# A change to a kernel

A Trainium2 kernel in raw Bass. Each change is traced through the code before it is run; then its result is given, and at the end why.

## The inputs

From the reference program:

~~~python
D_MODEL = 1024
BATCH = 1
SEQ = 256
DEPTH = 1
GRID_W = 64
CTX_LEN = 256
N_MIXERS = 2
N_HEADS = 16
HEAD_DIM = D_MODEL // N_HEADS
NA_MAX_ROWS = 8
NA_COLS = 16
POOL_SIZES = (2, 4, 8, 16)
N_POOL_GROUPS = len(POOL_SIZES)
POOL_GROUP_DIM = D_MODEL // N_POOL_GROUPS
N_EXPERTS = 32
TOP_K = 4
D_EXPERT = D_MODEL
SWIGLU_LIMIT = 7.0
SWIGLU_ALPHA = 1.702
RMS_EPS = 1e-6
N_ATTN_LAYERS = (DEPTH + N_MIXERS - 1) // N_MIXERS
N_POOL_LAYERS = DEPTH // N_MIXERS
kernel_name = 'hybrid_natten_pool_moe_dit'
_drawn_inputs = setup_inputs
def setup_inputs(seed: int = 0) -> dict:
    key = jax.random.key(seed)
    ks = jax.random.split(key, 20)
    f32 = jnp.float32
    D = D_MODEL
    nrm = lambda k, shape, s: jax.random.normal(k, shape, f32) * s
    return {
        'x': nrm(ks[0], (BATCH, SEQ, D), 1.0),
        'c': nrm(ks[1], (BATCH, D), 1.0),
        'ctx': nrm(ks[2], (BATCH, CTX_LEN, D), 1.0),
        'c_ctx': nrm(ks[3], (D,), 1.0),
        'ada_w': nrm(ks[4], (DEPTH, D, 6 * D), 0.5 * D ** -0.5),
        'ada_b': nrm(ks[5], (DEPTH, 6 * D), 0.02),
        'norm_g': 1.0 + nrm(ks[6], (DEPTH, 4, D), 0.05),
        'na_w_qkv': nrm(ks[7], (N_ATTN_LAYERS, D, 3 * D), D ** -0.5),
        'na_w_o': nrm(ks[8], (N_ATTN_LAYERS, D, D), D ** -0.5),
        'na_rpb': nrm(ks[9], (N_ATTN_LAYERS, N_HEADS, 2 * NA_MAX_ROWS - 1, 2 * NA_COLS - 1), 0.1),
        'pool_w': nrm(ks[10], (N_POOL_LAYERS, N_POOL_GROUPS, POOL_GROUP_DIM, POOL_GROUP_DIM), POOL_GROUP_DIM ** -0.5),
        'pool_b': nrm(ks[11], (N_POOL_LAYERS, N_POOL_GROUPS, POOL_GROUP_DIM), 0.02),
        'pool_scale': 1.0 + nrm(ks[12], (N_POOL_LAYERS, D), 0.1),
        'moe_w_router': nrm(ks[13], (DEPTH, D, N_EXPERTS), D ** -0.5),
        'moe_b_router': nrm(ks[14], (DEPTH, N_EXPERTS), 0.01),
        'moe_w_up': nrm(ks[15], (DEPTH, N_EXPERTS, D, 2 * D_EXPERT), D ** -0.5),
        'moe_b_up': nrm(ks[16], (DEPTH, N_EXPERTS, 2 * D_EXPERT), 0.02),
        'moe_w_down': nrm(ks[17], (DEPTH, N_EXPERTS, D_EXPERT, D), D_EXPERT ** -0.5),
        'moe_b_down': nrm(ks[18], (DEPTH, N_EXPERTS, D), 0.02),
    }
def setup_inputs(seed=0):
    import zlib
    import numpy as np
    out = dict(_drawn_inputs(seed))
    spreads = {}
    factors = {'na_rpb': 4.332, 'moe_b_up': 8.0, 'moe_b_down': 8.0, 'moe_b_router': 2.778}
    for name, (base, spread) in spreads.items():
        noise = np.random.default_rng([zlib.crc32(name.encode()), seed]).standard_normal(out[name].shape)
        drawn = base * np.exp(spread * noise) if base else spread * noise
        out[name] = __import__('jax').numpy.asarray(drawn.astype(out[name].dtype))
    for name, factor in factors.items():
        out[name] = (out[name] * factor).astype(out[name].dtype)
    return out
~~~

## The kernel

This version passes the check below. Parts that the changes do not touch are left out, as marked.

~~~python
from contextlib import ExitStack
import concourse.bass as bass
import numpy as np
from concourse import mybir
from concourse.alu_op_type import AluOpType as ALU
F32 = mybir.dt.float32
F32R = mybir.dt.float32r
BF16 = mybir.dt.bfloat16
I32 = mybir.dt.int32
ACT = mybir.ActivationFunctionType
AX = mybir.AxisListType
P = 128
D = 1024
TOK = 256
CTX = 256
KC = D // P
HEADS, HD = 16, 64
GRID_W, ROWS, WIN = 64, 4, 16
RPB_ROWS, RPB_COLS = 15, 31
E, TOPK = 32, 4
SLOTS = 64
TWICE = (6, 14, 22)
HALVES = (2, 4, 9, 11, 17, 19, 26, 28)
HALF_SLOTS = SLOTS // 2
SMALL_SHARE = TOK * TOPK * len(HALVES) // (E - 2)
MAX_EXTRA = SMALL_SHARE // (HALF_SLOTS + 1) + (TOK * TOPK - SMALL_SHARE) // (SLOTS + 1) + 1
SECOND = E - 1
FIXED_PLACES = E - 1
PLACE_OF = [p for p in range(FIXED_PLACES) for _ in range(2 if p in TWICE else 1)] + [FIXED_PLACES]
FIXED = len(PLACE_OF) - 1
NCOL = FIXED + 1 + MAX_EXTRA + 1
EPS = 1e-6
NEG = -1.0e30
NOT_A_LOGIT = -3.0e38
# ... lines 35 to 41 stand in the diff
def build(nc, x, c, ctx_in, c_ctx, ada_w, ada_b, norm_g, w_qkv, w_o, rpb, w_router, b_router,
          w_up, b_up, w_down, b_down, out):
    with ExitStack() as st:
# ... lines 45 to 51 left out
        pair = [st.enter_context(nc.psum_tensor(f"pair{i}", [P, 2, HALF], F32)) for i in range(4)]
        bank = [pair[i // 2][:, i % 2, :] for i in range(8)]
# ... lines 54 to 58 left out
        bias = tokens[:, :, :].rearrange("p a d -> p (a d)")[:, 0:BIAS_SLOTS * BIAS_ROWS * GRID_W].rearrange(
# ... lines 60 to 63 left out
        hT = hT_mem[:, :].rearrange("p (k t) -> p k t", k=KC)
# ... lines 65 to 69 left out
        q_mem = sb("q_mem", [P, KC * TOK])
        qT = q_mem[:, :].rearrange("p (k t) -> p k t", k=KC)
# ... lines 72 to 102 left out
        adab = sb("adab", [P, 3, HALF])
# ... lines 104 to 114 left out
        ident = sb("ident", [P, P])
        ones = sb("ones", [P, P])
        before = sb("before", [P, P])
# ... lines 118 to 123 left out
        condT = sb("condT", [P, KC, 32])
        gcol = sb("gcol", [P, 2 * KC])
        ada_rows = sb("ada_rows", [2 * KC, P])
        scol, hcol = sb("scol", [P, 4, 2, 2]), sb("hcol", [P, 4, 2, 2])
# ... lines 128 to 136 left out
        wr = sb("wr", [P, KC, E])
        br = sb("br", [P, E])
# ... lines 139 to 147 left out
        heavy, small_one, my_turn, twice, over, done = (tables[0:E, a:a + 1] for a in range(264, 270))
        middle_turn, heavy_lead, chosen_turn, upto, left, small_lead, at_half = (tables[0:E, a:a + 1] for a in range(272, 279))
# ... lines 150 to 155 left out
        zeros = sb("zeros", [1, P + HALF], BF16)
# ... lines 157 to 164 left out
        slot_in = [sem(f"slot_in{i}") for i in range(RING)]
        expert_in = [sem(f"expert_in{j}") for j in range(PER)]
        ring_free = sem("ring_free")
        split_step, x_split, ctx_high, ctx_split = sem("split_step"), sem("x_split"), sem("ctx_high"), sem("ctx_split")
        w_split, split_used = sem("w_split"), sem("split_used")
        in_g0, gcol_ready, cols_ready = sem("in_g0"), sem("gcol_ready"), sem("cols_ready")
        rowsT_done, mod_dve, mod_act = sem("rowsT_done"), sem("mod_dve"), sem("mod_act")
        in_c, in_adab, in_x, in_ctx = sem("in_c"), sem("in_adab"), sem("in_x"), sem("in_ctx")
        in_router, in_gain, in_res = sem("in_router"), sem("in_gain"), sem("in_res")
        in_bdown, in_bup, out_done = sem("in_bdown"), sem("in_bup"), sem("out_done")
        in_bias = [sem(f"in_bias{i}") for i in range(BIAS_SLOTS)]
        pool_step = sem("pool_step")
# ... lines 177 to 180 left out
        rows_ready, bc_done = sem("rows_ready"), sem("bc_done")
        bc_dve, bc_act = sem("bc_dve"), sem("bc_act")
        ssq_ready, ms_ready, rstd_ready = sem("ssq_ready"), sem("ms_ready"), sem("rstd_ready")
        mod_ready, tr_done, tr_act = sem("mod_ready"), sem("tr_done"), sem("tr_act")
        proj_done, proj_act, proj_dve = sem("proj_done"), sem("proj_act"), sem("proj_dve")
# ... lines 186 to 206 left out
        y_ready, y_split, slot_gates = sem("y_ready"), sem("y_split"), sem("slot_gates")
        lin_done, y_done = sem("lin_done"), sem("y_done")
        heavy_ready, heavy_counted, over_ready = sem("heavy_ready"), sem("heavy_counted"), sem("over_ready")
# ... lines 210 to 216 stand in the diff
            return (n + 8) % RING
        def tiles(b):
            rows = HALF_SLOTS if isinstance(b, int) and b < FIXED and PLACE_OF[b] in HALVES else SLOTS
            return P // rows, rows, D * rows // P
# ... lines 221 to 227 left out
                return late[:, :]
            return ring[:, 2 * i - 4:2 * i - 2, :].rearrange("p s n -> p (s n)")
        def proj_here(eng, i):
# ... lines 231 to 248 stand in the diff
            return ring[:, slot_of(n + i // 2), D * (i % 2):D * (i % 2) + D]
        def load_bias(eng, h):
            s = h % BIAS_SLOTS
            for half in range(2):
                first = (h * RPB_ROWS + 5 - half) * RPB_COLS + 15 - (GRID_W - 1)
                src = bass.AP(rpb.tensor, first, [[1, GRID_W], [RPB_COLS, BIAS_ROWS], [1, GRID_W]])
                dst = bias[64 * half:64 * half + 64, s, :]
                eng.dma_start(dst.rearrange("p (i c) -> p i c", i=BIAS_ROWS), src).then_inc(in_bias[s], 16)
        def number_of_blocks(eng):
# ... lines 258 to 264 stand in the diff
        BC_AT = [1, 3, 5, 7]
        ADA2_AT = 10
        block = st.enter_context(nc.Block())
# ... lines 268 to 288 stand in the diff
                src = source(n)
                dst = wchunk(n)
                if len(src.shape) == 3:
# ... lines 292 to 301 stand in the diff
                load_bias(sp, h)
            for n in range(ADA1, WO):
                load(n)
            for h in range(BIAS_SLOTS, HEADS):
                sp.wait_ge(bias_used, 2 * ((h - BIAS_SLOTS) // 2 + 1))
                load_bias(sp, h)
            for n in range(WO, EXP):
                load(n)
            up_2k = w_up[0].rearrange("e (j p k) n -> e j p (k n)", p=P, k=2)
            down_4k = w_down[0].rearrange("e (j p k) n -> e j p (k n)", p=P, k=4)
            def load_chunk(e, j, p):
                src = (up_2k[bass.ds(e, 1), j] if j < UPS else down_4k[bass.ds(e, 1), j - UPS])
                sp.dma_start(expert_chunk(p, j), src.rearrange("a p n -> (a p) n")).then_inc(expert_in[j], 16)
            def load_expert(e, p, chunks=range(PER)):
                for j in chunks:
                    sp.wait_ge(ring_free, EXP + PER * p + j - BUFS + 1)
                    sp.wait_ge(expert_in[j], 16 * p)
                    load_chunk(e, j, p)
            sp.wait_ge(ring_free, ADA2 + 1)
            sp.dma_start(bup, b_up[0]).then_inc(in_bup, 16)
            for j in range(3, PER):
                sp.wait_ge(ring_free, ADA2 + 2 * (j - 2) + 2)
                load_chunk(0, j, 0)
            sp.wait_ge(s_done, DUOS)
            load_chunk(0, 0, 0)
            sp.wait_ge(bias_used, DUOS)
            load_chunk(0, 1, 0)
            sp.wait_ge(bup_split, 1)
# ... lines 330 to 346 left out
            for t in range(2):
                for i in range(2):
                    h = slice(HALF * i, HALF * i + HALF)
                    sp.wait_ge(fin_ready, 2 * t + (i + 1))
                    sp.dma_start(out[0][P * t:P * t + P, h], tmp[:, t, h]).then_inc(out_done, 16)
            sp.wait_ge(out_done, 64)
        @block.gpsimd
        def _(pool):
            g = nc.gpsimd
            n = 0
            g.memset(ones[:, :], 1.0).then_inc(pool_step, 1)
            g.memset(ident[:, :], 0.0).then_inc(pool_step, 1)
# ... lines 359 to 362 left out
            pool.wait_ge(pool_step, 2)
# ... lines 364 to 371 left out
            g.affine_select(out=ident[:, :], in_=ident[:, :], compare_op=ALU.not_equal, fill=1.0, base=0,
# ... lines 373 to 375 left out
            def powers(k, cols):
                pool.wait_ge(ms_ready, k + 1)
                g.tensor_tensor(rstd[:, k, 0:cols], ms[:, k, 0:cols], neghalf[:, 0:1].to_broadcast([P, cols]),
                                ALU.pow).then_inc(rstd_ready, 1)
            powers(0, 2)
            powers(1, 2)
            pool.dma_start(wr[:, :, :], w_router[0].rearrange("(k p) e -> p k e", p=P)).then_inc(in_router, 16)
            pool.dma_start(br[:, :], b_router[0:1, :].to_broadcast([P, E])).then_inc(in_router, 16)
            pool.wait_ge(consts, 9)
            pool.wait_ge(rstd_ready, 2)
            for j in range(2):
                pool.wait_ge(pool_step, 2 + j)
                g.iota(qcol[64 * j:64 * j + 64, :], [[0, 1]], base=GRID_W - 1, channel_multiplier=-1,
                       allow_small_or_imprecise_dtypes=True).then_inc(pool_step, 1)
            pool.wait_ge(pool_step, 4)
            g.iota(wmask[:, :], [[1, GRID_W]], base=0, channel_multiplier=0,
                   allow_small_or_imprecise_dtypes=True).then_inc(pool_step, 1)
            pool.wait_ge(pool_step, 5)
            g.tensor_scalar(qcol[:, :], qcol[:, :], -float(WIN // 2), 0.0, ALU.add, ALU.max).then_inc(pool_step, 1)
            pool.wait_ge(pool_step, 6)
            g.tensor_scalar(qcol[:, :], qcol[:, :], float(GRID_W - WIN), 0.0, ALU.min, ALU.add).then_inc(pool_step, 1)
            pool.wait_ge(pool_step, 7)
            g.tensor_scalar(wmask[:, :], wmask[:, :], qcol[:, 0:1], None, ALU.subtract).then_inc(pool_step, 1)
            pool.wait_ge(pool_step, 8)
            g.tensor_scalar(wtmp[:, 0, :], wmask[:, :], 0.0, NEG, ALU.is_lt, ALU.mult).then_inc(pool_step, 1)
            g.tensor_scalar(wtmp[:, 1, :], wmask[:, :], float(WIN - 1), NEG, ALU.is_gt, ALU.mult).then_inc(pool_step, 1)
            pool.wait_ge(pool_step, 10)
            g.tensor_tensor(wmask[:, :], wtmp[:, 0, :], wtmp[:, 1, :], ALU.add).then_inc(pool_step, 1)
            pool.wait_ge(pool_step, 11)
            for j in range(4):
                pool.wait_ge(ctx_high, j + 1)
                g.tensor_tensor(hT_low[:, 2 * j:2 * j + 2, TOK:2 * TOK], hT[:, 2 * j:2 * j + 2, TOK:2 * TOK],
                                h_high[j][:, :, TOK:2 * TOK], ALU.subtract).then_inc(ctx_split, 1)
            def gain_row(i):
                if i == 1:
                    pool.wait_ge(split_used, 24)
                else:
                    pool.wait_ge(bc_dve, 2 * i - 2)
                pool.dma_start(gain, norm_g[0][i:i + 1, :].to_broadcast([P, D])).then_inc(in_gain, 16)
            def mask_bias(h):
# ... lines 416 to 418 left out
                g.tensor_tensor(rows8, rows8, wmask[:, :].unsqueeze(1).to_broadcast([P, BIAS_ROWS, GRID_W]),
                                ALU.add).then_inc(bias_ready, 1)
# ... lines 421 to 433 left out
            for k in range(2, 6):
                powers(k, 1)
            powers(6, 1)
            powers(7, 1)
        @block.scalar
        def _(sc):
            s = nc.scalar
            sc.dma_start(crow[0:KC, :], c.rearrange("a (k p) -> (a k) p", p=P)).then_inc(in_c, 16)
            sc.dma_start(crow[KC:2 * KC, :], c_ctx.rearrange("(k p) -> k p", p=P)).then_inc(in_c, 16)
            sc.dma_start(grow[0:KC, :], norm_g[0][0:1, :].rearrange("a (k p) -> (a k) p", p=P)).then_inc(in_g0, 16)
# ... lines 444 to 450 stand in the diff
            sc.wait_ge(cond_ready, 1)
# ... lines 452 to 478 stand in the diff
            def take_shift2(i):
                sc.wait_ge(bc_done, 2 + i + 1)
                s.activation(shift2[:, HALF * i:HALF * i + HALF], bank[7][:, :], ACT.Copy).then_inc(bc_act, 1)
            def softmax_exp(m):
# ... lines 483 to 485 left out
                for j in range(2):
                    s.activation(probs[2 * (m % 2) + j], pair[m % 2][:, j, :], ACT.Exp, bias=nmax[:, m % 2, j:j + 1],
                                 accum_out=psum_p[:, m % 2, j:j + 1]).then_inc(exp_ready, 1)
            def take_probsT(m):
                sc.wait_ge(pT_done, m + 1)
                if m >= 2:
                    sc.wait_ge(o_done, m - 1)
                a = 2 * (m % 2)
# ... lines 494 to 500 stand in the diff
                    sc.dma_start(ada_rows[k:k + 4, :], adab[row:row + 1, g, :].rearrange("a (m p) -> a m p", p=P)).then_inc(in_rows, 16)
            for m in range(DUOS):
# ... lines 503 to 507 left out
                if m - 2 in BC_AT[2:]:
                    take_shift2(BC_AT.index(m - 2) - 2)
# ... lines 510 to 512 left out
            def take_exp_gate(t):
                sc.wait_ge(exp_gate_in, t + 1)
                s.activation(small[:, 8 + t, :], small[:, t, :], ACT.Exp, bias=nmax[:, 0, t:t + 1]).then_inc(exp_gate, 1)
            def take_x1T(t, half):
                i = 2 * t + half
                sc.wait_ge(x1T_done, i + 1)
                s.activation(x1T[:, 4 * half:4 * half + 4, P * t:P * t + P], bank[i][:, :].rearrange("p (k t) -> p k t", k=4),
                             ACT.Copy).then_inc(x1T_ready, 1)
            def take_part_logit(t):
                sc.wait_ge(part_logit_done, t + 1)
                s.activation(part_logit[:, t, :], bank[4 + 2 * t][:, 0:P], ACT.Copy).then_inc(part_logit_ready, 1)
# ... lines 524 to 588 left out
        def _(ve):
# ... lines 590 to 599 left out
            ve.wait_ge(pool_step, 2)
# ... lines 601 to 603 left out
            def make_turns():
# ... lines 605 to 609 left out
                while b <= FIXED:
# ... lines 611 to 614 left out
                    else:
                        while end <= FIXED and turns[PLACE_OF[end]] - end == turns[PLACE_OF[b]] - b:
                            end += 1
                        d.tensor_scalar(turn[:, b:end], block_no[:, b:end], float(turns[PLACE_OF[b]] - b), None, ALU.add)
                    b = end
                d.tensor_scalar(number[:, :], pmod[0:E, :], 1.0, None, ALU.add)
                d.tensor_scalar(last_one[:, :], pmod[0:E, :], float(SECOND), None, ALU.is_equal)
                step(d.tensor_scalar(middle[:, :], pmod[0:E, :], float(SECOND), None, ALU.is_lt))
                for p in TWICE:
                    b = PLACE_OF.index(p) + 1
                    d.memset(turn_rank[:, b:b + 1], -float(SLOTS))
                step(d.scalar_tensor_tensor(middle[:, :], pmod[0:E, :], 0.0, middle[:, :], ALU.is_gt, ALU.mult))
# ... lines 627 to 633 stand in the diff
                for t in range(2 * part, 2 * part + 2):
# ... lines 635 to 663 stand in the diff
                h = hT[:, 2 * j:2 * j + 2, 0:TOK]
                step(d.tensor_copy(h_high[j][:, :, 0:TOK], h))
                d.tensor_tensor(hT_low[:, 2 * j:2 * j + 2, 0:TOK], h, h_high[j][:, :, 0:TOK], ALU.subtract).then_inc(x_split, 1)
            def high_ctx(j):
                ve.wait_ge(mod_dve, 4 + j + 1)
# ... lines 669 to 713 stand in the diff
                ve.wait_ge(bc_done, i + 1)
                h = slice(HALF * i, HALF * i + HALF)
                d.tensor_tensor(gate1[:, h], bank[7][:, :], gain[:, h], ALU.mult).then_inc(bc_dve, 1)
            def scores(m):
# ... lines 718 to 721 left out
                sl, b0 = pair[m % 2][:, :, 0:256], 2 * p % BIAS_SLOTS
                d.tensor_tensor(sl, sl, bias[:, b0:b0 + 2, 2 * GRID_W * (1 - t):2 * GRID_W * (1 - t) + 256], ALU.add).then_inc(bias_used, 1)
# ... lines 724 to 732 left out
            def take_o(p):
                ve.wait_ge(o_done, 2 * p + 2)
                d.tensor_copy(by_row(oT[:, p, :]), backwards(bank[6][:, 0:TOK])).then_inc(o_ready, 1)
# ... lines 736 to 937 left out
            def finish(t):
                ve.wait_ge(gated, t + 1)
                ve.wait_ge(rstd_ready, 7 + t)
                for i in range(2):
                    h = slice(HALF * i, HALF * i + HALF)
                    d.scalar_tensor_tensor(tmp[:, t, h], tmp[:, t, h], rstd[:, 6 + t, 0:1], x1[:, t, h],
                                           ALU.mult, ALU.add).then_inc(fin_ready, 1)
# ... lines 945 to 953 left out
        def _(pe):
            mm, tr = nc.tensor.matmul, nc.tensor.transpose
# ... lines 956 to 958 left out
            tr(bank[1][:, 2 * KC:4 * KC], grow, ident[0:2 * KC, 0:2 * KC])
            tr(bank[1][:, 0:2 * KC], csig, ident[0:2 * KC, 0:2 * KC]).then_inc(c_T, 1)
            pe.wait_ge(cond_ready, 2)
            def idle_products(dst, count):
                for _ in range(count):
                    mm(dst[:, 0:P], ident[:, :], ident[:, :], start=True, stop=True)
            def transpose_tokens(i):
# ... lines 966 to 1020 stand in the diff
                    elif k == KC - 1:
                        last.then_inc(proj_done, 1)
            def score(m):
# ... lines 1024 to 1026 left out
                for j in range(2):
                    p0 = HD * j
                    last = mm(pair[m % 2][:, j, :], qT[p0:p0 + HD, p, P * t:P * t + P], kT[p0:p0 + HD, p, :],
# ... lines 1030 to 1039 left out
            def mix(m):
# ... lines 1041 to 1044 left out
                for kc in range(4):
                    for j in range(2):
                        h = 2 * p + j
# ... lines 1048 to 1055 stand in the diff
            for m in range(DUOS):
                if m == ADA2_AT:
                    pe.wait_ge(bc_act, 2)
                    ada(2, 7)
                if m >= 1:
                    transpose_probs(m - 1)
                if m + 2 < DUOS:
                    score(m + 2)
# ... lines 1064 to 1070 stand in the diff
                    else:
                        pe.wait_ge(bc_act, 1)
                    broadcast(1, BC1[i:i + 1], [7])
                if m >= 2:
                    mix(m - 2)
# ... lines 1076 to 1082 stand in the diff
            pe.wait_ge(o_ready, HEADS // 2)
            for t in range(2):
                for i in range(2):
                    for k in range(KC):
                        if t == 0 and i == 0 and k % 2 == 0:
                            chunk_here(pe, WO + k // 2)
                        if t == 1 and i == 1 and k == 0:
                            pe.wait_ge(wr_ready, 1)
                        last = mm(bank[4 + 2 * t + i][:, :], oT[:, k, P * t:P * t + P],
                                  wpair(WO, k)[:, HALF * i:HALF * i + HALF], start=k == 0, stop=k == KC - 1)
                        if t == 1 and i == 1 and k % 2 == 1:
                            last.then_inc(ring_free, 1)
# ... lines 1095 to 1098 left out
            mm(bank[3][:, 0:E], ones[:, :], wr_sum, start=True, stop=True).then_inc(logit0_done, 1)
# ... lines 1100 to 1131 left out
            def gather(b, frees=False):
                parts, rows, cols = tiles(b)
# ... lines 1134 to 1141 left out
            def transpose_xe(b):
                pe.wait_ge(xe_ready, b + 1)
                for j in range(KC // tiles(b)[0]):
                    c0 = 2 * P * (j // 2) + j % 2
# ... lines 1146 to 1196 left out
            def block_step(b, p, is_first=False, is_again=False, is_last=True):
                parts, rows, cols = tiles(b)
                def up_out(half, n):
                    out_ = bank[half][rows * n:rows * n + rows, 0:cols]
                    return out_ if parts == 2 else out_.rearrange("p (c j) -> p c j", j=2)
                def up_columns(w, half, n):
                    c0 = D * half + HALF * (n if parts == 2 else n // 2)
# ... lines 1204 to 1284 left out
                for k in range(KC):
                    half, j = k // 4, k % 4
# ... lines 1287 to 1291 left out
                    for n in range(parts):
                        c0 = cols * n % HALF
# ... lines 1294 to 1328 left out
~~~

## The check

Each version is built for the chip and then run in the instruction-level simulator with its race detector on. The run must end, and the outputs must be finite and agree with the reference within bounds. A version can fail by a data race, a semaphore race, a deadlock, NaN or inf, wrong values, a read of memory that it has not written, or a refusal by the build. The simulator fills memory that was never written with NaN and refuses most reads of bytes that still belong to an earlier tile.

## Change 1, to the kernel above

~~~diff
--- before.py
+++ after.py
@@ -35,7 +35,11 @@
 LIMIT, ALPHA = 7.0, 1.702
 HALF = 512
 RING = 12
-ADA0, QK, VV, ADA1, ADA2, WO, EXP = 0, 8, 16, 20, 28, 36, 40
+ADA0, KK, VV, ADA1, ADA2, WO, EXP = 0, 12, 16, 20, 28, 36, 40
+QQ = (4, 9, 10, 11)
+ADA0_CHUNKS = ((0, 1, 2, 3), (5, 6, 7, 8))
+ADA0_FREED = (4, 9)
+Q_BANK = 4
 PER, UPS = 6, 4
 BUFS = 9
 BIAS_SLOTS, BIAS_ROWS = 10, 6
@@ -210,7 +214,8 @@
         part_done, acc_done = sem("part_done"), sem("acc_done")
         gated, fin_ready = sem("gated"), sem("fin_ready")
         def chunk_here(eng, n):
-            eng.wait_ge(slot_in[n % RING], 16 * (n // RING + 1))
+            twice = n % RING in ADA0_CHUNKS[0] + ADA0_CHUNKS[1]
+            eng.wait_ge(slot_in[n % RING], 16 * (n // RING + 1 + twice))
         def expert_chunk_here(eng, p, j):
             eng.wait_ge(expert_in[j], p * 16 + 16)
         def slot_of(n):
@@ -231,18 +236,25 @@
             if i % 8 == 7:
                 eng.wait_ge(split_used, i + 1)
             else:
-                eng.wait_ge(proj_done, i + 1 - i // 8)
+                eng.wait_ge(proj_done, KC // 2 + i - 8 + 1 - (i - 8) // 8)
+        def q_bank(b):
+            return bank[Q_BANK + b][:, :]
+        def step_chunk(s):
+            return (QQ[s // 2] if s < KC else KK + (s - KC) // 2)
         def step_columns(s):
-            what, k = s // KC, s % KC
-            if what < 2:
-                return slot_of(QK + k), slice(D * what, D * what + D)
-            return slot_of(VV + k // 2), slice(D * (k % 2), D * (k % 2) + D)
+            return slot_of(step_chunk(s)), slice(D * (s % 2), D * (s % 2) + D)
         def token_rows(src):
             return src[0].rearrange("(t p) d -> p t d", p=P)
         def by_row(t):
             return t.rearrange("p (r c) -> p r c", c=GRID_W)
         def backwards(t):
             return by_row(t)[:, :, ::-1]
+        def two_rows(b):
+            return by_row(q_mem[:, HALF * b:HALF * b + HALF])
+        def ada_row(k):
+            return 2 * (k // 4) + k % 2
+        def ada_group(k):
+            return k // 2 % 2
         def wchunk(n):
             return ring[:, slot_of(n), :]
         def wpair(n, i):
@@ -258,7 +270,7 @@
             eng.wait_ge(tables_ready, 1)
             return eng.value_load(total_i[0:1, 0:1], min_val=FIXED + 1, max_val=FIXED + 1 + MAX_EXTRA)
         LAST_BANKS = ((6, 7), (0, 1))
-        TR_BANK = [2 + i % 6 for i in range(8)]
+        TR_BANK = [2, 3, 4, 5, 2, 3, 2, 3]
         BC1 = [(0, 0), (0, 1), (0, 2), (0, 3)]
         DUOS = HEADS
         MASK_AT = [5 + i for i in range(HEADS - BIAS_SLOTS)]
@@ -268,21 +280,24 @@
         @block.sync
         def _(sp):
             ada_k = ada_w[0].rearrange("(k p) n -> k p n", p=P)
-            qkv_k = w_qkv[0].rearrange("(k p) n -> k p n", p=P)
-            v_2k = w_qkv[0].rearrange("(j k p) n -> j p k n", p=P, k=2)
+            qkv_2k = w_qkv[0].rearrange("(j k p) n -> j p k n", p=P, k=2)
             wo_2k = w_o[0].rearrange("(j k p) n -> j p k n", p=P, k=2)
             def source(n):
-                if n < QK:
-                    return ada_k[n - ADA0, :, 0:2048]
-                if n < VV:
-                    return qkv_k[n - QK, :, 0:2048]
+                if n in QQ:
+                    return qkv_2k[QQ.index(n), :, :, 0:D]
                 if n < ADA1:
-                    return v_2k[n - VV, :, :, 2048:3072]
+                    what = 1 + (n - KK) // 4
+                    return qkv_2k[(n - KK) % 4, :, :, D * what:D * what + D]
                 if n < ADA2:
                     return ada_k[n - ADA1, :, 2048:4096]
                 if n < WO:
                     return ada_k[n - ADA2, :, 4096:6144]
                 return wo_2k[n - WO, :, :, :]
+            def load_half_of_modulation(half, i):
+                n = ADA0_CHUNKS[half][i]
+                for k in range(2):
+                    src = ada_k[2 * i + k, :, 0:2 * D].rearrange("p (s c) -> p s c", s=2)[:, :, HALF * half:HALF * half + HALF]
+                    sp.dma_start(wpair(n, k).rearrange("p (s c) -> p s c", s=2), src).then_inc(slot_in[n % RING], 16)
             def load(n):
                 if n >= RING:
                     sp.wait_ge(ring_free, n - RING + 1)
@@ -292,10 +307,16 @@
                     dst = dst.rearrange("p (k n) -> p k n", k=2)
                 sp.dma_start(dst, src).then_inc(slot_in[n % RING], 16)
             sp.dma_start(tokens[:, 0:2, :], token_rows(x)).then_inc(in_x, 16)
-            for n in range(4):
-                load(n)
+            for i in range(4):
+                load_half_of_modulation(0, i)
+            load(QQ[0])
+            load(QQ[1])
+            for i in range(4):
+                load_half_of_modulation(1, i)
+            load(QQ[2])
             sp.dma_start(tokens[:, 2:4, :], token_rows(ctx_in)).then_inc(in_ctx, 16)
-            for n in range(4, ADA1):
+            load(QQ[3])
+            for n in range(KK, ADA1):
                 load(n)
             sp.wait_ge(tr_done, 8)
             for h in range(BIAS_SLOTS):
@@ -444,7 +465,12 @@
             sc.dma_start(grow[KC:2 * KC, :], norm_g[0][2:3, :].rearrange("a (k p) -> (a k) p", p=P)).then_inc(in_g0, 16)
             sc.wait_ge(adab_zero, 1)
             for r in range(2):
-                sc.dma_start(adab[r:r + 97:32, :, :], ada_b[0].rearrange("(g j n) -> j g n", g=3, j=4)).then_inc(in_adab, 16)
+                b0 = ada_b[0][0:2 * D].rearrange("(s x j n) -> s j x n", s=2, x=2, j=2)
+                for kind in range(2):
+                    at = r + 64 * kind
+                    sc.dma_start(adab[at:at + 33:32, 0, :].rearrange("j (x n) -> j x n", x=2), b0[kind]).then_inc(in_adab, 16)
+            for r in range(2):
+                sc.dma_start(adab[r:r + 97:32, 1:3, :], ada_b[0][2 * D:6 * D].rearrange("(g j n) -> j g n", g=2, j=4)).then_inc(in_adab, 16)
             sc.wait_ge(in_c, 32)
             s.activation(csig, crow, ACT.Sigmoid).then_inc(c_sig, 1)
             sc.wait_ge(c_T, 1)
@@ -452,27 +478,42 @@
             s.activation(gcol[:, :], bank[1][:, 2 * KC:4 * KC], ACT.Copy).then_inc(gcol_ready, 1)
             s.activation(condT[:, :, 0:2], bank[1][:, 0:2 * KC].rearrange("p (r k) -> p k r", r=2),
                          ACT.Copy).then_inc(cond_ready, 1)
-            for t in range(4):
-                sc.wait_ge(in_x if t < 2 else in_ctx, 16)
+            def squares(t):
                 s.activation(kT_mem[:, D * t:D * t + D], tokens[:, t, :], ACT.Square,
                              accum_out=ssq[:, t:t + 1]).then_inc(ssq_ready, 1)
-            for i in range(8):
+            def take_tokens(i):
                 sc.wait_ge(tr_done, i + 1)
                 t, k0 = i // 2, 4 * (i % 2)
                 s.activation(hT[:, k0:k0 + 4, P * t:P * t + P], bank[TR_BANK[i]][:, :].rearrange("p (k t) -> p k t", k=4),
                              ACT.Copy).then_inc(tr_act, 1)
+            def modulate_odd(part, chunks):
+                for k in chunks:
+                    h = hT[:, k, TOK * part:TOK * part + TOK]
+                    s.activation(h, h, ACT.Identity, bias=hcol[:, ada_row(k), ada_group(k), part:part + 1],
+                                 scale=scol[:, ada_row(k), ada_group(k), part:part + 1]).then_inc(mod_act, 1)
+            sc.wait_ge(in_x, 16)
+            squares(0)
+            squares(1)
+            for i in range(4):
+                take_tokens(i)
+            sc.wait_ge(tr_act, 4)
             sc.wait_ge(cols_ready, 4)
+            modulate_odd(0, (1, 3))
+            sc.wait_ge(cols_ready, 8)
+            modulate_odd(0, (5, 7))
+            sc.wait_ge(in_ctx, 16)
+            squares(2)
+            squares(3)
+            for i in range(4, 8):
+                take_tokens(i)
             sc.wait_ge(tr_act, 8)
-            for part in range(2):
-                for k in range(1, KC, 2):
-                    h = hT[:, k, TOK * part:TOK * part + TOK]
-                    s.activation(h, h, ACT.Identity, bias=hcol[:, k % 4, k // 4, part:part + 1],
-                                 scale=scol[:, k % 4, k // 4, part:part + 1]).then_inc(mod_act, 1)
-            for i in range(0, 24, 2):
+            modulate_odd(1, range(1, KC, 2))
+            for b in range(0, KC // 2, 2):
+                sc.wait_ge(proj_done, b + 1)
+                s.activation(two_rows(b), backwards(q_bank(b)), ACT.Copy, scale=HD ** -0.5).then_inc(proj_act, 1)
+            for i in range(8, 24, 2):
                 proj_here(sc, i)
-                if i < 8:
-                    s.activation(by_row(qT[:, i, :]), backwards(bank[i % 8][:, 0:TOK]), ACT.Copy, scale=HD ** -0.5).then_inc(proj_act, 1)
-                elif i < 16:
+                if i < 16:
                     s.activation(kT[:, i - 8, :], bank[i % 8][:, :], ACT.Copy).then_inc(proj_act, 1)
                 else:
                     s.activation(v[:, (i - 16) // 2, 0:HALF], bank[i % 8][:, :], ACT.Copy).then_inc(proj_act, 1)
@@ -494,7 +535,7 @@
                 s.activation(probsT[:, a:a + 2, :, :].rearrange("p u k t -> p (u k t)"),
                              pair[2][:, :, :].rearrange("p u c -> p (u c)"), ACT.Copy).then_inc(pT_ready, 1)
             def turn_rows(g, first_row):
-                sc.wait_ge(rows_ready, g + 1)
+                sc.wait_ge(rows_ready, g + 2)
                 for j in range(2):
                     row = first_row + 32 * j
                     k = KC * (g - 1) + 4 * j
@@ -627,7 +668,7 @@
             make_turns()
             def mean_squares(k, src, cols):
                 d.tensor_scalar(ms[:, k, 0:cols], src, 1.0 / D, EPS, ALU.mult, ALU.add).then_inc(ms_ready, 1)
-            for part in range(2):
+            def norm_tokens(part):
                 ve.wait_ge(ssq_ready, 2 * part + 2)
                 mean_squares(part, ssq[:, 2 * part:2 * part + 2], 2)
                 ve.wait_ge(rstd_ready, part + 1)
@@ -635,29 +676,30 @@
                     d.tensor_scalar(tokens[:, t, :], tokens[:, t, :], rstd[:, part, t % 2:t % 2 + 1], None,
                                     ALU.mult).then_inc(mod_ready, 1)
             def take_rows(g):
-                ve.wait_ge(ring_free, (ADA0, ADA1, ADA2)[g] + KC)
-                if g == 0:
-                    ve.wait_ge(in_adab, 32)
-                else:
-                    ve.wait_ge(rowsT_done if g == 1 else bc_done, (1, 4)[g - 1])
-                b = (0, 7, 7)[g]
+                ve.wait_ge(ring_free, (ADA1, ADA2)[g - 1] + KC)
+                ve.wait_ge(rowsT_done if g == 1 else bc_done, (2, 4)[g - 1])
                 rows = adab[:, g, :]
-                d.tensor_tensor(rows, bank[b][:, :], rows, ALU.add).then_inc(rows_ready, 1)
-            take_rows(0)
-            ve.wait_ge(gcol_ready, 1)
-            ve.wait_ge(rowsT_done, 1)
-            cols = bank[1][:, :].rearrange("p (m j s) -> p m j s", m=4, j=4)
-            gains = gcol[:, 0:KC].rearrange("p (j m) -> p m j", m=4)
-            for part in range(2):
-                d.scalar_tensor_tensor(scol[:, :, :, part], cols[:, :, 2:4, part], 1.0, gains, ALU.add, ALU.mult).then_inc(cols_ready, 1)
-                d.tensor_copy(hcol[:, :, :, part], cols[:, :, 0:2, part]).then_inc(cols_ready, 1)
-            ve.wait_ge(cols_ready, 4)
-            ve.wait_ge(tr_act, 8)
-            def modulate_even(part, chunks=range(0, KC, 2)):
+                d.tensor_tensor(rows, bank[7][:, :], rows, ALU.add).then_inc(rows_ready, 1)
+            def take_columns(half):
+                n = slice(TOK * half, TOK * half + TOK)
+                ve.wait_ge(ring_free, ADA0_FREED[half])
+                ve.wait_ge(in_adab, 96)
+                d.tensor_tensor(adab[:, 0, n], bank[0][:, n], adab[:, 0, n], ALU.add).then_inc(rows_ready, 1)
+                if half == 0:
+                    ve.wait_ge(gcol_ready, 1)
+                ve.wait_ge(rowsT_done, half + 1)
+                m = slice(2 * half, 2 * half + 2)
+                cols = bank[1][:, n].rearrange("p (m j s) -> p m j s", m=2, j=4)
+                gains = gcol[:, 4 * half:4 * half + 4].rearrange("p (j m) -> p m j", m=2)
+                for part in range(2):
+                    d.scalar_tensor_tensor(scol[:, m, :, part], cols[:, :, 2:4, part], 1.0, gains, ALU.add, ALU.mult).then_inc(cols_ready, 1)
+                    d.tensor_copy(hcol[:, m, :, part], cols[:, :, 0:2, part]).then_inc(cols_ready, 1)
+                ve.wait_ge(cols_ready, 4 * half + 4)
+            def modulate_even(part, chunks):
                 for k in chunks:
                     h = hT[:, k, TOK * part:TOK * part + TOK]
-                    d.tensor_scalar(h, h, scol[:, k % 4, k // 4, part:part + 1], hcol[:, k % 4, k // 4, part:part + 1],
-                                    ALU.mult, ALU.add).then_inc(mod_dve, 1)
+                    d.tensor_scalar(h, h, scol[:, ada_row(k), ada_group(k), part:part + 1],
+                                    hcol[:, ada_row(k), ada_group(k), part:part + 1], ALU.mult, ALU.add).then_inc(mod_dve, 1)
             def split_x(j):
                 ve.wait_ge(mod_dve, j + 1)
                 ve.wait_ge(mod_act, j + 1)
@@ -669,45 +711,58 @@
                 ve.wait_ge(mod_act, 4 + j + 1)
                 d.tensor_copy(h_high[j][:, :, TOK:2 * TOK], hT[:, 2 * j:2 * j + 2, TOK:2 * TOK]).then_inc(ctx_high, 1)
             def split_weights(s):
-                if s < 8:
-                    chunk_here(ve, QK + s)
-                elif s >= 16 and s % 2 == 0:
-                    chunk_here(ve, VV + (s - 16) // 2)
+                if s % 2 == 0:
+                    chunk_here(ve, step_chunk(s))
                 if s >= 2:
                     ve.wait_ge(split_used, s - 1)
                 slot, cols = step_columns(s)
                 w = ring[:, slot, cols]
                 step(d.tensor_copy(w_high[s % 2], w))
                 d.tensor_tensor(ring_low[:, slot, cols], w, w_high[s % 2], ALU.subtract).then_inc(w_split, 1)
+            def take_queries():
+                for b in range(1, KC // 2, 2):
+                    ve.wait_ge(proj_done, b + 1)
+                    d.tensor_scalar(two_rows(b), backwards(q_bank(b)), HD ** -0.5, None, ALU.mult).then_inc(proj_dve, 1)
             def take_projections(what):
                 for i in range(8 * what + 1, 8 * what + 8, 2):
                     proj_here(ve, i)
-                    if what == 0:
-                        d.tensor_scalar(by_row(qT[:, i, :]), backwards(bank[i % 8][:, 0:TOK]), HD ** -0.5, None, ALU.mult).then_inc(proj_dve, 1)
-                    elif what == 1:
+                    if what == 1:
                         d.tensor_copy(kT[:, i - 8, :], bank[i % 8][:, :]).then_inc(proj_dve, 1)
                     else:
                         d.tensor_copy(v[:, (i - 16) // 2, HALF:D], bank[i % 8][:, :]).then_inc(proj_dve, 1)
+            norm_tokens(0)
+            take_columns(0)
+            ve.wait_ge(tr_act, 4)
             modulate_even(0, (0, 2))
             split_x(0)
-            ve.wait_ge(pool_step, 11)
             split_weights(0)
             split_x(1)
             split_weights(1)
+            split_weights(2)
+            split_weights(3)
+            take_columns(1)
             modulate_even(0, (4, 6))
             split_x(2)
             split_x(3)
-            split_weights(2)
-            modulate_even(1)
-            split_weights(3)
-            for j in range(4):
+            split_weights(4)
+            split_weights(5)
+            ve.wait_ge(pool_step, 11)
+            norm_tokens(1)
+            split_weights(6)
+            split_weights(7)
+            ve.wait_ge(tr_act, 8)
+            modulate_even(1, range(0, KC, 2))
+            high_ctx(0)
+            split_weights(8)
+            for j in range(1, 4):
                 high_ctx(j)
-                split_weights(4 + j)
-            for what in range(1, 3):
-                split_weights(8 * what)
-                take_projections(what - 1)
-                for k in range(1, KC):
-                    split_weights(8 * what + k)
+            take_queries()
+            for k in range(1, KC):
+                split_weights(8 + k)
+            split_weights(16)
+            take_projections(1)
+            for k in range(1, KC):
+                split_weights(16 + k)
             take_projections(2)
             def make_gate1(i):
                 ve.wait_ge(in_gain, 16)
@@ -966,55 +1021,99 @@
                 t, k0 = i // 2, 4 * (i % 2)
                 pe.wait_ge(mod_ready, t + 1)
                 if i >= 6:
-                    pe.wait_ge(tr_act, i - 5)
+                    pe.wait_ge(tr_act, i - 1)
                 for j in range(4):
                     last = tr(bank[TR_BANK[i]][:, P * j:P * j + P], tokens[:, t, P * (k0 + j):P * (k0 + j) + P], ident[:, :])
                 last.then_inc(tr_done, 1)
             def ada(g, b):
                 for k in range(KC):
-                    n = (ADA0, ADA1, ADA2)[g] + k
+                    n = (ADA1, ADA2)[g - 1] + k
                     chunk_here(pe, n)
                     for j in range(4):
                         last = mm(bank[b][32 * j:32 * j + 32, :], condT[:, k, :], wchunk(n)[:, HALF * j:HALF * j + HALF],
                                   start=k == 0, stop=k == KC - 1)
                     last.then_inc(ring_free, 1)
-                    if g == 0:
-                        for i in {3: (0, 1), 4: (2, 3), 6: (4, 5), 7: (6, 7)}.get(k, ()):
-                            transpose_tokens(i)
+            def ada_half(half, pairs):
+                for i in pairs:
+                    n = ADA0_CHUNKS[half][i]
+                    chunk_here(pe, n)
+                    for k in (2 * i, 2 * i + 1):
+                        for j in range(4):
+                            c0 = D * (k % 2) + TOK * j
+                            last = mm(bank[0][32 * j:32 * j + 32, TOK * half:TOK * half + TOK], condT[:, k, :],
+                                      wchunk(n)[:, c0:c0 + TOK], start=k == 0, stop=k == KC - 1)
+                    last.then_inc(ring_free, 1)
+            def turn_columns(half):
+                pe.wait_ge(rows_ready, half + 1)
+                for m in (2 * half, 2 * half + 1):
+                    last = tr(bank[1][:, P * m:P * m + P], adab[:, 0, P * m:P * m + P], ident[:, :])
+                last.then_inc(rowsT_done, 1)
             def broadcast(g, jobs, banks):
                 for (r, j), b in zip(jobs, banks):
                     mm(bank[b][:, :], sel[32 * j:32 * j + 32, r, :], adab[32 * j:32 * j + 32, g, :],
                        start=True, stop=True).then_inc(bc_done, 1)
-            ada(0, 0)
-            pe.wait_ge(rows_ready, 1)
-            for m in range(4):
-                last = tr(bank[1][:, P * m:P * m + P], adab[:, 0, P * m:P * m + P], ident[:, :])
-            last.then_inc(rowsT_done, 1)
-            idle_products(bank[0], 16)
-            for s in range(24):
-                what, k = s // KC, s % KC
+            ada_half(0, (0, 1, 2))
+            for i in range(4):
+                transpose_tokens(i)
+            ada_half(0, (3,))
+            turn_columns(0)
+            idle_products(bank[0][:, TOK:HALF], 8)
+            def parts_of(s):
+                k = s % KC
                 pe.wait_ge(w_split, s + 1)
-                if what == 0:
+                if s < KC:
                     pe.wait_ge(x_split, k // 2 + 1)
-                elif what == 1:
+                elif s < 2 * KC:
                     pe.wait_ge(ctx_split, k // 2 + 1)
                 slot, cols = step_columns(s)
                 w_parts = ring_low[:, slot, cols], w_high[s % 2], w_high[s % 2]
                 h_parts = h_high[k // 2][:, k % 2, :], h_high[k // 2][:, k % 2, :], hT_low[:, k, :]
+                return list(enumerate(zip(w_parts, h_parts)))
+            def query_step(k, tiles=range(KC)):
+                parts = parts_of(k)
+                if k == 0:
+                    pe.wait_ge(tr_act, 4)
+                    for b in range(KC // 2):
+                        mm(q_bank(b), zeros[:, 0:P], zeros[:, P:P + HALF], start=True, stop=False)
+                for i in tiles:
+                    for part, (w, h) in parts:
+                        last = mm(q_bank(i // 2)[:, TOK * (i % 2):TOK * (i % 2) + TOK], w[:, P * i:P * i + P], h[:, 0:TOK],
+                                  start=False, stop=False)
+                        if part == 0 and i == KC - 1 and k % 2 == 1:
+                            last.then_inc(ring_free, 1)
+                    if i == KC - 1:
+                        last.then_inc(split_used, 1)
+                    if k == KC - 1 and i % 2 == 1:
+                        mm(q_bank(i // 2), zeros[:, 0:P], zeros[:, P:P + HALF], start=False, stop=True).then_inc(proj_done, 1)
+            for k in range(3):
+                query_step(k)
+            ada_half(1, range(4))
+            query_step(3, (0, 1))
+            turn_columns(1)
+            query_step(3, range(2, KC))
+            for k in range(4, 7):
+                query_step(k)
+            for i in range(4, 8):
+                transpose_tokens(i)
+            query_step(7)
+            for s in range(KC, 3 * KC):
+                what, k = s // KC, s % KC
+                parts = parts_of(s)
                 for i in range(8):
-                    n = 8 * what + i
-                    if what > 0 and k == 0:
-                        pe.wait_ge(proj_act if n % 2 == 0 else proj_dve, (n - 8) // 2 + 1)
-                    for part, (w, h) in enumerate(zip(w_parts, h_parts)):
-                        if what < 2:
-                            cols = TOK * (what + 1)
-                            out_, left, right = bank[i][:, 0:cols], w[:, P * i:P * i + P], h[:, 0:cols]
+                    if k == 0 and what == 1 and i >= Q_BANK:
+                        b = i - Q_BANK
+                        pe.wait_ge(proj_act if b % 2 == 0 else proj_dve, b // 2 + 1)
+                    elif k == 0 and what == 2:
+                        pe.wait_ge(proj_act if i % 2 == 0 else proj_dve, 2 + i // 2 + 1)
+                    for part, (w, h) in parts:
+                        if what == 1:
+                            out_, left, right = bank[i][:, :], w[:, P * i:P * i + P], h
                         else:
                             t, j = i // 2, i % 2
                             out_, left, right = bank[i][:, :], h[:, P * t:P * t + P], w[:, HALF * j:HALF * j + HALF]
                         last = mm(out_, left, right,
                                   start=k == 0 and part == 0, stop=k == KC - 1 and part == 2)
-                        if part == 0 and i == 7 and (what == 1 or (what == 2 and k % 2 == 1)):
+                        if part == 0 and i == 7 and k % 2 == 1:
                             last.then_inc(ring_free, 1)
                     if i == 7:
                         last.then_inc(split_used, 1)
@@ -1048,8 +1147,8 @@
                         last = mm(bank[6][HD * j:HD * j + HD, P * t:P * t + P], v[:, kc, HD * h:HD * h + HD],
                                   probsT[:, 2 * (m % 2) + j, kc, :], start=kc == 0, stop=kc == 3)
                 last.then_inc(o_done, 1)
-            pe.wait_ge(proj_act, 12)
-            pe.wait_ge(proj_dve, 12)
+            pe.wait_ge(proj_act, 10)
+            pe.wait_ge(proj_dve, 10)
             score(0)
             score(1)
             ada(1, 7)
@@ -1064,7 +1163,7 @@
                 if m in BC_AT:
                     i = BC_AT.index(m)
                     if i == 0:
-                        pe.wait_ge(rows_ready, 2)
+                        pe.wait_ge(rows_ready, 3)
                         pe.wait_ge(dve_step, 1)
                     elif i < 3:
                         pe.wait_ge(bc_dve, i)
@@ -1076,7 +1175,7 @@
             transpose_probs(DUOS - 1)
             mix(DUOS - 2)
             mix(DUOS - 1)
-            pe.wait_ge(rows_ready, 3)
+            pe.wait_ge(rows_ready, 4)
             broadcast(2, BC1, range(4))
             pe.wait_ge(in_rows, 64)
             tr(bank[7][:, 0:2 * KC], ada_rows[:, :], ident[0:2 * KC, 0:2 * KC]).then_inc(colsT_done, 1)
~~~

### Trace

1. The diff, in order.
- Constants: ADA0 chunks become (0..3) and (5..8), queries QQ=(4,9,10,11), KK=12, Q_BANK=4.
- `chunk_here`: one more 16 for the doubled slots.
- `proj_here`, `q_bank`, `step_chunk`, `two_rows`, `ada_row`, `ada_group`: new thresholds and indices. TR_BANK=[2,3,4,5,2,3,2,3].
- Sync: new sources, split modulation loads, new load order (slot_in, ring).
- Scalar: six `adab` DMAs (in_adab); squares, token copies and odd modulation split per part; queries taken per bank; `turn_rows` waits g+2.
- Vector: `norm_tokens`, `take_columns`, `take_queries` and a new call order (ms_ready, rstd_ready, cols_ready, pool_step).
- Tensor: `ada_half`, `turn_columns`, `query_step`, the projection loop, thresholds 10, 3, 4.
- The GpSimd block has no hunk.

2. Slot counts. Chunk 0 gets two DMAs of 16, and `chunk_here(0)` waits 16*(0+1+1)=32. Chunk 4 gets one and waits 16. Chunk 12 returns to semaphore 0 and waits 48 = 32+16. Chunk 16 uses semaphore 4 and waits 32 = 16+16. Each wait asks for the full count.

3. Are ring slots freed in load order? `ada_half(0, ...)` gives ring_free 1..4, query step 1 frees chunk 4 (5), `ada_half(1, ...)` frees 5..8 (9), and steps 3, 5, 7 free 9, 10, 11 (12). K steps free 12..15 and V steps 16..19, ending at 20=ADA1. `load(12)` waits ring_free 1, which means chunk 0. ADA0_FREED=(4, 9) names the end of each half. Consistent.

4. Modulation layout. For half x, product j reads columns D*(k%2)+256j of a block holding [shift 512, scale 512], so row group j holds kind j//2, sub-block j%2. The bias DMA writes rows r+64*kind and +32, columns x*256+n, from `(s x j n)`, which is the same map. Six DMAs make in_adab 96, the value waited for. Feature chunk k lies in half k//4, group k//2%2, parity k%2; `ada_row`=2*(k//4)+k%2 and `ada_group`=k//2%2 agree.

5. PSUM. Bank 0: `idle_products` writes columns 256..383 only after rows_ready 1, so the Vector read of 0..255 is over. Banks 4 and 5 held token transposes; `pe.wait_ge(tr_act, 4)` precedes the zero products that open the query banks. Those products have start=True over all 512 columns, setting the bits on zeros, so the two 256-column tiles accumulate with start=False; the Trainium skill's PSUM page describes that behaviour. Transposes 6 and 7 wait tr_act 5 and 6, the copies of 4 and 5 out of banks 2 and 3. The write of `zeros` is in left-out lines.

6. Projection counts. Queries give proj_done 1..4. For i=8, `proj_here` waits 4+1=5; for i=14, 11; for i=15, split_used 16; for i=16, 4+9-1=12; for i=22, 18. proj_act and proj_dve are each 2+4+4=10, and K's banks 4..7 wait 1 or 2. V's bank 0 waits proj_act 3, the copy of i=8. All match. rows_ready runs 1, 2 for the halves and 3, 4 for `take_rows(1)` and `take_rows(2)`, matching the new waits.

7. Vector call order against GpSimd. The new sequence is `norm_tokens(0)`, `take_columns(0)`, ..., `split_weights(5)`, then
`ve.wait_ge(pool_step, 11)`
`norm_tokens(1)`.
Can GpSimd reach pool_step 11 while Vector stands at that wait? The two memsets give 2. Then come `powers(0, 2)` and `powers(1, 2)`, and only after them `pool.wait_ge(rstd_ready, 2)` and the mask work: two iotas (3, 4), the wmask iota (5), two qcol steps (6, 7), the subtract (8), two wtmp steps (9, 10), the add (11). The value 11 therefore lies behind `powers(1, 2)`.

8. What does `powers(1, 2)` need? `pool.wait_ge(ms_ready, k + 1)` with k=1 asks for ms_ready 2. `mean_squares` does the increment: `norm_tokens(0)` gives 1 and `norm_tokens(1)` gives 2. The latter call stands after the pool_step wait. Before the change, the `for part in range(2)` loop issued both mean squares ahead of the wait, so that order closed; moving part 1 behind it reverses the dependence.

9. Could another line supply the missing count? Left-out lines 359 to 375 precede `powers`, but the printed chain `wait 2+j`, 4, 5, ... 11 numbers its own nine increments from a base of 2, so none of those reach 11 early. Could ms_ready reach 2 otherwise? The later uses, k from 2 on, sit on Vector after this point. The queue is strict FIFO, so Vector cannot skip the wait. `pool.wait_ge(rstd_ready, 2)` ahead of the iotas likewise needs `powers(1, 2)`.

10. Does anything earlier stop first? Vector reaches the wait: tr_act 4 comes from PE transposes 0..3, which need mod_ready 1 and 2 from `norm_tokens(0)`, itself needing `powers(0, 2)`, which GpSimd issues before blocking. cols_ready 4 and 8 follow from `turn_columns`; split_used 4 follows from query step 3. Vector thus arrives, with GpSimd held at ms_ready 2.

11. Weighing. Counts, layout and bank reuse hold in the printed lines. The wait cycle is independent of timing: Vector waits for pool_step 11, GpSimd waits for ms_ready 2, and each increment lies behind the other's wait. PE then stalls at transpose 4 on mod_ready 3. The forecast is a deadlock on every schedule.

Verdict before the run: it deadlocks (chance of passing: 3 in 100).

### Result

The version deadlocked.

~~~text
DeadlockException: Deadlock detected!
simulate(): machine quiescent with 18 timeline(s) still parked — deadlock:
  core 0 I-1797: parked on SemWait { wait: SyncWait { sync_type: semaphore, id: 164, ant_name: Some("ms_ready"), wait_mode: sem_ge_imm, wait_value: Some(2), wait_reg: None }, receive_overhead_ns: 35 }
  core 0 I-1967: parked on SemWait { wait: SyncWait { sync_type: semaphore, id: 167, ant_name: Some("tr_done"), wait_mode: sem_ge_imm, wait_value: Some(5), wait_reg: None }, receive_overhead_ns: 8 }
[cut]
~~~

## Trying a fix

Steps 7 to 9 found this fault. `ms_ready` 2 in I-1797 is the wait in `powers(1, 2)`; `tr_done` 5 in I-1967 is that in `take_tokens(4)`, starved as step 11 implies. Swapping the two Vector lines supplies part 1's mean square first.

~~~diff
--- before.py
+++ after.py
@@ -747,6 +747,6 @@
             split_weights(4)
             split_weights(5)
+            norm_tokens(1)
             ve.wait_ge(pool_step, 11)
-            norm_tokens(1)
             split_weights(6)
             split_weights(7)
~~~

`norm_tokens(1)` needs `ssq_ready` 4, which Scalar reaches after `cols_ready` 8, already supplied by `take_columns(1)`. GpSimd then passes `powers(1, 2)` and reaches `pool_step` 11 without further Vector work. The wait still precedes `split_weights(6)`. The remaining risk is scratch storage in left-out lines: if the mask buffers share bytes with data of splits 0 to 5, a race hidden by the deadlock would appear. Chance of passing: 80 in 100.

The patched version failed with a data race.

~~~text
RaceCondition: Single-core race (core 0)
WRITE(pT_mem) without proper synchronization with prior op READ(pT_high) which is PE instruction #197, but this WRITE is only synchronized with PE instructions through #194.
Prior Instruction I-3205 :  PE Matmult out=[dt.float32@pair2_set:[[1024, 128], [1, 256]]] in=[dt.float32r@hT_low_set+2048:[[4096, 128], [1, 256]], dt.float32r@pT_high_set:[[1024, 128], [1, 128]]] start_tensor_calc=False stop_tensor_calc=False tile_size=(128, 128) tile_position=(0, 0) 
[cut]
~~~

### A second try, on top of the first

The first fault is gone; the race it hid shows. The message names a read by PE #197: left operand `pT_high`, `hT_low` at 2048 = 4*512, output bank 4. That is the third product of `query_step(4)`, reading `w_high[0]`. The write to `pT_mem` is covered only through #194, three products earlier: the end of step 3, `split_used` 4. Vector waits for that in `split_weights(5)` before raising `ms_ready` 2, which releases GpSimd's mask work; its scratch likely shares `w_high[0]`'s bytes. Change 1 placed splits 0 to 5 ahead of the `pool_step` 11 wait. The scratch must be finished before `split_weights(0)`. So the wait returns there, and `powers(1, 2)`, which needs the later context sums, moves behind the mask work, leaving the change's order of queries and context intact.

~~~diff
--- before.py
+++ after.py
@@ -400,9 +400,8 @@
                                 ALU.pow).then_inc(rstd_ready, 1)
             powers(0, 2)
-            powers(1, 2)
             pool.dma_start(wr[:, :, :], w_router[0].rearrange("(k p) e -> p k e", p=P)).then_inc(in_router, 16)
             pool.dma_start(br[:, :], b_router[0:1, :].to_broadcast([P, E])).then_inc(in_router, 16)
             pool.wait_ge(consts, 9)
-            pool.wait_ge(rstd_ready, 2)
+            pool.wait_ge(rstd_ready, 1)
             for j in range(2):
                 pool.wait_ge(pool_step, 2 + j)
@@ -424,4 +423,5 @@
             g.tensor_tensor(wmask[:, :], wtmp[:, 0, :], wtmp[:, 1, :], ALU.add).then_inc(pool_step, 1)
             pool.wait_ge(pool_step, 11)
+            powers(1, 2)
             for j in range(4):
                 pool.wait_ge(ctx_high, j + 1)
@@ -736,4 +736,5 @@
             modulate_even(0, (0, 2))
             split_x(0)
+            ve.wait_ge(pool_step, 11)
             split_weights(0)
             split_x(1)
@@ -748,5 +749,4 @@
             split_weights(5)
             norm_tokens(1)
-            ve.wait_ge(pool_step, 11)
             split_weights(6)
             split_weights(7)
~~~

GpSimd now needs only `ms_ready` 1 and its constants to reach `pool_step` 11, so Vector's earlier wait closes. `powers(1, 2)` then gives `rstd_ready` 2 before any `ctx_high` wait, so `norm_tokens(1)` can proceed. The scratch is dead before any weight split. Risk remains where left-out buffers relied on the old `ms_ready` 2 to order mask scratch after the context squares, or where a further hidden fault follows. Chance of passing: 82 in 100.

The patched version passed the check.

The run confirms that the deadlock and the race are gone; the patched version was not run on a chip. It cures both. It gives up weight splits that start before the masks are done, and `powers(1, 2)` ahead of them. That the mask scratch shares bytes with `w_high[0]` is inferred: the printed message does not name the writing instruction, and the buffers stand in left-out lines. The first try's "starved as step 11 implies" is wrong: PE stops at `query_step(6)`, on `w_split` 7.

## Why change 1 failed

The deciding rule comes from the code: a wait cannot be met by an increment that lies behind it through the other engine. Before the change, the `for part in range(2)` loop issued both `mean_squares` calls ahead of the `pool_step` wait, so the GpSimd order was safe. The Trainium skill's page on debugging hangs names an unsatisfiable set of semaphore waits as a cause of hangs, so a chip would hang too.

The second rule is that bytes used for two purposes need order between the last use of one and the first write of the other. The old wait ahead of `split_weights(0)` likely gave that order, by ending the mask work first. The swap in the first try kept the wait behind six splits, which left the write free to meet reads by PE that it had not waited for.

The trace in hindsight. The forecast was right, and by the real cause. Steps 7 and 8 decided it.

Step 11 is false in "PE then stalls at transpose 4 on mod_ready 3". Vector has issued only `split_weights(0)` to `split_weights(5)`, so `w_split` stops at 6, and PE stops earlier, at `query_step(6)`, which waits for `w_split` 7.

The trace asked whether the moved `pool_step` wait can be met, but not what it had protected ahead of `split_weights(0)`. The first try's race, gone once the wait was back there, points to a second fault.

The patched version keeps the chunk counts, modulation layout and bank reuse of steps 2 to 6, and the check accepts them. Step 5 left the write of `zeros` to left-out lines.

To carry over. When a loop over parts is split and one part is moved behind a wait on another engine, check whether that engine reaches the awaited count without first needing the moved part. List its queue in order up to the awaited increment, with every wait on the way. When work is moved ahead of a wait, ask also which bytes that wait protected.
